# A change to a kernel

A Trainium2 kernel in raw Bass. Each change is traced through the code before it is run; then its result is given, and at the end why.

## The inputs

From the reference program:

~~~python
D_MODEL = 1024
BATCH = 1
SEQ = 1024
DEPTH = 1
D_MIX = D_MODEL
D_A = D_MIX // 2
D_B = D_MIX - D_A
CHUNK = 128
H_A = 4
HD_A = D_A // H_A
H_B = 4
HD_B = D_B // H_B
CONV_W = 31
D_FF = 4 * D_MODEL
IN_COLS = 2 * D_A + 2 * D_B
EPS = 1e-6
DEPTH_2 = 2
N_A_LAYERS = DEPTH_2 // 2
N_B_LAYERS = DEPTH_2 - N_A_LAYERS
QB = 128
DA_HEAD_DIM = 64
DA_HEADS = D_MODEL // (2 * DA_HEAD_DIM)
DA_QK = DA_HEADS * 2 * DA_HEAD_DIM
DA_V = DA_HEADS * 2 * DA_HEAD_DIM
DA_IN = 2 * DA_QK + DA_V + DA_V
LAMBDA_INIT = tuple(0.8 - 0.6 * math.exp(-0.3 * l) for l in range(N_A_LAYERS))
SB_HEAD_DIM = 64
SB_HEADS = D_MODEL // SB_HEAD_DIM
SB_W = SB_HEADS * SB_HEAD_DIM
SB_IN = SB_W + SB_W
ROPE_THETA = 500000.0
ROT_DIM = DA_HEAD_DIM // 4
RMS_EPS = 1e-6
_drawn_inputs = setup_inputs
def setup_inputs(seed=0):
    out = dict(first_inputs(seed))
    for name, value in second_inputs(seed + 1).items():
        if name != "x":
            out[name + "_2"] = value
    return out
def setup_inputs(seed=0):
    import zlib
    import numpy as np
    out = dict(_drawn_inputs(seed))
    spreads = {}
    factors = {'sgu_ln_g': 3.856,
     'sgu_ln_b': 8.0,
     'conv_ln_b': 4.939,
     'a_norm_2': 4.021,
     'a_q_norm_2': 8.0,
     'a_k_norm_2': 8.0,
     'a_lq1_2': 7.542,
     'a_lk1_2': 5.4,
     'a_lk2_2': 4.772,
     'a_subln_2': 6.245,
     'kv_norm_2': 7.005,
     'b_norm_2': 7.102}
    for name, (base, spread) in spreads.items():
        noise = np.random.default_rng([zlib.crc32(name.encode()), seed]).standard_normal(out[name].shape)
        drawn = base * np.exp(spread * noise) if base else spread * noise
        out[name] = __import__('jax').numpy.asarray(drawn.astype(out[name].dtype))
    for name, factor in factors.items():
        out[name] = (out[name] * factor).astype(out[name].dtype)
    return out
~~~

## The kernel

This version passes the check below. Parts that the changes do not touch are left out, as marked.

~~~python
import math
from contextlib import ExitStack
import concourse.bass as bass
from concourse import mybir
F32 = mybir.dt.float32
F16 = mybir.dt.float16
BF16 = mybir.dt.bfloat16
I32 = mybir.dt.int32
ALU = mybir.AluOpType
ACT = mybir.ActivationFunctionType
AX = mybir.AxisListType
P = 128
S = 1024
D = 1024
NT = S // P
# ... lines 16 to 31 left out
    def up(self, *key, by=1):
        self.n += by
        self.value[key] = self.n
        return self.sem, by
    def at(self, *key):
        return self.sem, self.value.get(key, 1)
    def last(self):
        return self.sem, self.n
class Nothing:
    def then_inc(self, sem, by):
        return self
class Program:
    def __init__(self, engine=None):
        self.engine, self.passed = engine, {}
    def wait_ge(self, sem, value):
        if sem and self.passed.get(sem.name, 0) < value:
            self.passed[sem.name] = value
            if self.engine:
                self.engine.wait_ge(sem, value)
# ... lines 51 to 64 left out
    def tensor_tensor(self, *a):
        return self.engine.tensor_tensor(*a) if self.engine else Nothing()
    def tensor_scalar(self, *a):
        return self.engine.tensor_scalar(*a) if self.engine else Nothing()
    def scalar_tensor_tensor(self, out, in0, scalar, in1, op0, op1):
        if not self.engine:
            return Nothing()
        return self.engine.scalar_tensor_tensor(out=out, in0=in0, scalar=scalar, in1=in1, op0=op0, op1=op1)
# ... lines 73 to 76 left out
    def tensor_reduce(self, *a, **k):
        return self.engine.tensor_reduce(*a, **k) if self.engine else Nothing()
    def reciprocal(self, *a):
        return self.engine.reciprocal(*a) if self.engine else Nothing()
# ... lines 81 to 86 left out
class Banks:
    def __init__(self, ps):
        self.aps = [ps[:, 512 * i:512 * i + 512] for i in range(8)]
        self.turn, self.place, self.held, self.before, self.emptied = 0, {}, {}, {}, {}
    def again(self):
        self.turn, self.held = 0, {}
    def take(self, key, among=range(8)):
        i = among[self.turn % len(among)]
        self.turn += 1
        return self.take_at(key, i)
    def take_at(self, key, i):
        self.place[key], self.before[key] = i, self.held.get(i)
        self.held[i] = key
        return self.aps[i]
    def ap(self, key):
        return self.aps[self.place.get(key, 0)]
    def empty(self, keys, signal, *mark):
        up = signal.up(*mark)
        for key in keys:
            self.emptied[key] = signal.last()
        return up
# ... lines 108 to 115 left out
TILES += [("w_kv_2", 512 * _c, 0) for _c in range(4)] + [("b_w_in_2", 512 * _c, 0) for _c in range(4)]
TILES += [("b_w_out_2", 0, 0), ("b_w_out_2", 512, 0)]
# ... lines 118 to 135 stand in the diff
        def sb(name, shape, dt=F32):
            return ctx.enter_context(nc.sbuf_tensor(name, shape, dt))
        signals = {}
        def sig(name):
            if name not in signals:
                signals[name] = Signal(ctx.enter_context(nc.semaphore("s_" + name)))
            return signals[name]
# ... lines 143 to 162 left out
        PB = sb("PB", [P, 256])
        qg, kg, subln = PB[:, 0:64], PB[:, 64:128], PB[:, 128:256]
# ... lines 165 to 173 left out
        orr = sb("orr", [P, 16])
        epst = sb("epst", [P, 1])
        PS = ctx.enter_context(nc.psum_tensor("PS", [P, 4096], F32))
        banks = Banks(PS)
# ... lines 178 to 182 left out
        def col(i, n=1):
            return scl[:, i:i + n]
# ... lines 185 to 188 left out
        def w_scale(i, j=0):
            return col(51 + 2 * (i % 3) + j)
# ... lines 191 to 248 left out
        SQ2 = R2[:, 0:4096].rearrange("p (k n) -> p k n", k=8)
# ... lines 250 to 263 left out
        GG = R0[:, :].rearrange("p (t d) -> p t d", t=8)
# ... lines 265 to 267 left out
        X3 = view_kt(R3)
# ... lines 269 to 276 left out
        taps_order = ([(0, w) for w in range(1, 7)]
# ... lines 278 to 283 stand in the diff
        q_units = [(c, t) for c in range(2) for t in range(4)] + [(c, t) for c in range(2) for t in range(4, 8)]
        qk_units = [(0, c, t) for c, t in q_units] + [(1, c, t) for c in range(2) for t in range(NT)]
        da_groups = [(i, range(h, h + n)) for i in range(NT) for n in [(4, 2, 1, 1, 1, 1, 1, 1)[i]]
                     for h in range(0, 8, n)]
        da_first = sum(i < 4 for i, _ in da_groups)
# ... lines 289 to 325 left out
        def tensor(e):
            full = sig("bank_full")
            def product_t(i, m, n, rhs, key, bank=None, ready=None):
# ... lines 329 to 365 left out
            def spread(*key):
                b = banks.take(("spread",) + key)
                e.wait_ge(*sig("diagonal").at(*key))
                e.wait_ge(*banks.free(("spread",) + key))
                e.matmul(b, ones[:, :], dg[:, :, :].rearrange("p t q -> p (t q)"),
                         start=True, stop=True).then_inc(*full.up("spread", *key))
# ... lines 372 to 501 left out
            def up(c):
                for z, (mi, n) in enumerate(half_first):
                    if c == 0 and z == 1:
                        sums("norm2", 1)
                    if c == 0 and z == 2:
                        spread("norm2", 1)
                    product_t(UP[c], mi, n, h_rhs, ("up", c, mi, n), ready=h_ready("norm2", n))
# ... lines 509 to 517 left out
                up(c)
# ... lines 519 to 529 stand in the diff
                b = banks.take(("qt", u))
                e.wait_ge(*sig("rotated").at(u))
                e.wait_ge(*banks.free(("qt", u)))
                for h in range(4):
                    mm = e.transpose(b[:, 128 * h:128 * h + 128], qkb(u)[:, 128 * h:128 * h + 128], ident[:, :])
                mm.then_inc(*full.up("qt", u))
            for u, (which, c, t) in enumerate(qk_units):
                if u == 1:
                    sums("final", 1)
                if u == 2:
                    spread("a_norm_2", 1)
# ... lines 541 to 558 stand in the diff
                    at = 512 * g + 128 * k
                    mm = e.transpose(b[:, 128 * k:128 * k + 128], GG[:, i, at:at + 128], ident[:, :])
                mm.then_inc(*full.up("ot", i, g))
            e.wait_ge(*sig("constants").at("mask_q"))
            e.wait_ge(*sig("bank_dve").at("qt", 31))
# ... lines 564 to 593 left out
            for u in range(N + 3):
# ... lines 595 to 611 left out
                    mm.then_inc(*full.up("pva", i, hs[-1]))
# ... lines 613 to 630 stand in the diff
                        sums("kv_norm_2", 1)
                    if c == 0 and z == 2:
                        spread("kv_norm_2", 1)
                    product_t(32 + c, mi, n, h_rhs, ("k2", c, mi, n), ready=h_ready("kv_norm_2", n))
# ... lines 635 to 658 left out
            def scores(groups):
                items = []
# ... lines 661 to 738 left out
        def vector(e):
            full, step = sig("bank_full"), sig("dve_step")
            def measure(i):
                e.wait_ge(*sig("raw1" if i == 1 else "raw").at(i))
                e.tensor_reduce(w_col(i, 0), w_raw(i), AX.X, ALU.max,
                                apply_absolute_value=True).then_inc(*sig("w_peak").up(i))
            def power(inv, f, top, bits=14):
                e.tensor_scalar(inv, top, TINY, 2.0 ** -bits, ALU.max, ALU.mult).then_inc(*step.up())
                e.wait_ge(*step.last())
                e.tensor_scalar(inv.bitcast(I32), inv.bitcast(I32), EXPONENT, None,
                                ALU.bitwise_and).then_inc(*step.up())
                e.wait_ge(*step.last())
# ... lines 751 to 769 stand in the diff
            def h_scale(i, norm):
                at = NORM[norm]
                scale(i, HINV[:, at:at + 1])
            def inverse(name, n):
                e.wait_ge(*sig("root").at(name, n))
                e.reciprocal(rs[:, 4 * n:4 * n + 4], st[:, 4 * n:4 * n + 4]).then_inc(*step.up())
            def diagonal(before, key, r):
                e.wait_ge(*step.last())
                if before:
                    e.wait_ge(*full.at("spread", *before))
                e.tensor_tensor(dg[:, :, :], ident[:, :].rearrange("p (o q) -> p o q", o=1).broadcast_to([P, 4, P]),
                                rs[:, r:r + 4].rearrange("p (t o) -> p t o", o=1).broadcast_to([P, 4, P]),
                                ALU.mult).then_inc(*sig("diagonal").up(*key))
            def normalize(name, n, X, raw, ks=range(8)):
# ... lines 784 to 798 left out
            def residual(X, k, n, key, i, j=0):
                e.wait_ge(*full.at(*key))
                e.wait_ge(*sig("w_scale").at(i, j))
                x = X[:, k, cols512(n)]
                e.scalar_tensor_tensor(x, banks.ap(key), w_scale(i, j), x, ALU.mult,
                                       ALU.add).then_inc(*banks.empty([key], sig("bank_dve"), *key))
# ... lines 805 to 936 left out
                e.tensor_scalar(g, g, col(118 + j), None, ALU.mult).then_inc(*sig("qk_gains").up(j))
# ... lines 938 to 1098 left out
                e.tensor_tensor(st[:, 16 + c:20 + c], st[:, 16 + c:20 + c], banks.ap(("sums", "final", n))[:, 4:8],
                                ALU.mult).then_inc(*banks.empty([("sums", "final", n)], sig("bank_dve"), "final", n))
# ... lines 1101 to 1104 left out
            def final_h(n, ks):
                normalize("a_norm_2", n, XT, lambda k: SQF[n][:, k, :], ks)
# ... lines 1107 to 1113 left out
                    e.scalar_tensor_tensor(tokens4(x), tokens4(x), gain("final_g", k), tokens4(b), ALU.mult,
                                           ALU.mult).then_inc(*up_)
# ... lines 1116 to 1118 left out
            e.wait_ge(*full.at("spread", "norm2", 1))
# ... lines 1120 to 1128 left out
                    split_f(7)
                down(key, j + 1)
# ... lines 1131 to 1142 stand in the diff
            def qk_norm(u):
# ... lines 1144 to 1165 stand in the diff
                e.tensor_tensor(qk_dst(u, 1), banks.ap(key).rearrange("p (h q) -> p h q", h=4), qk_dst(u, 0),
                                ALU.subtract).then_inc(*banks.empty([key], sig("bank_dve"), *key))
            for u in range(32):
                if u == 1:
                    final_factors(1)
                    diagonal(("final_g", 0), ("a_norm_2", 1), 12)
                if u in (2, 3):
                    final_h(1, range(4 * u - 8, 4 * u - 4))
# ... lines 1174 to 1194 stand in the diff
                e.wait_ge(*sig("o_rs").at(i // 4))
                e.tensor_tensor(o3, o3, r3, ALU.mult).then_inc(*sig("o_gated_dve").up(i))
            def finish_start(bt4):
                l1, m = l_sum(0, 4 * bt4, 0, 32), oss2[:, 32 * bt4:32 * bt4 + 32]
                e.wait_ge(*sig("exp").at(da_first - 1 if bt4 == 0 else len(da_groups) - 1, 1))
                e.tensor_tensor(l1, l1, l1, ALU.mult).then_inc(*step.up())
                e.wait_ge(*step.last())
                e.wait_ge(*sig("o_sum").at(4 * bt4 + 3, 1))
# ... lines 1203 to 1222 stand in the diff
                c, m = sides[0], da_scale(u, sides[0])
                if len(sides) == 2:
# ... lines 1225 to 1233 left out
                e.tensor_reduce(out, z, AX.X, ALU.max, negate=True).then_inc(*step.up())
                e.wait_ge(*step.last())
# ... lines 1236 to 1238 left out
            for u in range(N + 4):
# ... lines 1240 to 1260 left out
                if 3 <= u < N + 3 and da_groups[u - 3][1][-1] % 4 == 3:
# ... lines 1262 to 1266 left out
                    e.wait_ge(*sig("gg_gain").at(i))
                    e.wait_ge(*sig("o_square").at(i, g))
                    e.tensor_tensor(gg, banks.ap(("pva", i, g)), gg, ALU.mult).then_inc(
                        *banks.empty([("pva", i, g)], sig("o_out"), i, g))
                    e.tensor_reduce(oss2[:, c0:c0 + 4], sqb.rearrange("p (h e) -> p h e", h=4), AX.X,
# ... lines 1272 to 1308 stand in the diff
                        inverse("kv_norm_2", 1)
                        diagonal(("kv_norm_2", 0), ("kv_norm_2", 1), 4)
# ... lines 1311 to 1327 left out
            for c in range(2):
# ... lines 1329 to 1337 left out
                e.wait_ge(*step.last())
                e.tensor_scalar(nsc[:, c:c + 1], zsc[:, c:c + 1], -1.0, None, ALU.mult).then_inc(*sig("zsc").up(c))
# ... lines 1340 to 1348 stand in the diff
                    key = ("gt", i, g)
# ... lines 1350 to 1353 left out
            def gate_factor(i):
                e.wait_ge(*sig("g_top").at(i))
                power(col(63 + i), col(40 + i), col(32 + i)).then_inc(*sig("g_factor").up(i))
            N = len(sb_groups)
            for u in range(N + 3):
                if u < N:
# ... lines 1360 to 1362 left out
                    for x in range(n):
# ... lines 1364 to 1369 stand in the diff
                        g = hs[-1] // 8
                        gg = GG[:, i, cols512(g)]
                        e.wait_ge(*full.at("pvb", i, hs[-1]))
                        e.wait_ge(*sig("bank_act").at("g2", i, 1))
                        e.tensor_tensor(gg, banks.ap(("pvb", i, g)), gg, ALU.mult).then_inc(
                            *banks.empty([("pvb", i, g)], sig("g_gated"), i, g))
                if u < N:
# ... lines 1377 to 1380 left out
                    e.wait_ge(*step.last())
                    e.tensor_tensor(eb, eb, ec, ALU.mult).then_inc(*sig("joined_b").up(u))
                if u >= 3 and sb_groups[u - 3][1][-1] == 15:
                    i = sb_groups[u - 3][0]
                    e.wait_ge(*sig("g_gated").at(i, 1))
                    e.tensor_reduce(col(24 + i), GG[:, i, :], AX.X, ALU.max,
                                    apply_absolute_value=True).then_inc(*sig("g_peak").up(i))
# ... lines 1388 to 1407 left out
        def scalar(e):
            full = sig("bank_full")
            def convert(i):
# ... lines 1411 to 1421 left out
            def feed(i, use):
                if (i, use) in CONVERT:
                    convert(CONVERT[i, use])
# ... lines 1425 to 1432 left out
            def root(name, n):
                e.wait_ge(*full.at("sums", name, n))
                e.wait_ge(*sig("constants").at("eps"))
                e.activation(st[:, 4 * n:4 * n + 4], banks.ap(("sums", name, n))[:, 0:4], ACT.Sqrt, bias=epst[:, 0:1],
                             scale=1.0 / D).then_inc(*banks.empty([("sums", name, n)], sig("root"), name, n))
            def normalize(name, n, raw, ks=range(8), ready=None):
                if ready:
                    e.wait_ge(*ready)
                for k in ks:
                    e.wait_ge(*sig("h_raw").at(name, n, k))
                    e.copy(HT[:, 4 * n:4 * n + 4, 0, k, :], tokens4(raw(k))).then_inc(*sig("h_high").up(name, n, k))
# ... lines 1444 to 1615 left out
            def split_f(c):
                e.wait_ge(*sig("ff_factor").at(c))
                e.wait_ge(*(full.at("down", c - 2, 7, 1) if c > 1 else full.at("out", 1, 1, 1, 3)))
                for n in range(2):
                    e.activation(FH[c % 2][:, 0, :, cols512(n)], FT[:, :, cols512(n)], ACT.Copy,
                                 scale=col(114 + c % 2)).then_inc(*sig("f_high").up(c, n))
            def final_roots(n):
                c = 4 * n
                e.wait_ge(*full.at("sums", "final", n))
                e.activation(st[:, c:c + 4], banks.ap(("sums", "final", n))[:, 0:4], ACT.Sqrt, bias=epst[:, 0:1],
                             scale=1.0 / D).then_inc(*sig("final_root").up(n))
                e.wait_ge(*sig("bank_dve").at("final", n))
                e.activation(st[:, 8 + c:12 + c], st[:, 16 + c:20 + c], ACT.Sqrt, bias=epst[:, 0:1],
                             scale=1.0 / D).then_inc(*sig("final_root2").up(n))
            def final_h(n, ks):
                normalize("a_norm_2", n, lambda k: SQF[n][:, k, :], ks, full.at("up", 7, 3, 1))
# ... lines 1632 to 1640 left out
            for j, key in enumerate(ff_end[0]):
                if j == 1:
                    split_f(7)
                feed(DOWN[6], j + 1)
            e.wait_ge(*sig("final_gains").at())
            for j, key in enumerate(ff_end[1]):
# ... lines 1647 to 1656 stand in the diff
            e.wait_ge(*full.at("spread", "mix", 1, 3))
            e.wait_ge(*sig("v_norm").at(NT - 1))
            e.dma_start(rope, A["c_rope"].rearrange("(t p) f -> p t f", p=P)).then_inc(*sig("rope_in").up(by=16))
# ... lines 1660 to 1666 stand in the diff
                    e.wait_ge(*sig("qk_sum").at(u - 1))
                e.activation(sqb, banks.ap(key), ACT.Square, scale=w_scale(i)).then_inc(*sig("qk_square").up(u))
                e.wait_ge(*sig("qk_sum").at(u))
                e.activation(orr[:, 0:8], oss[:, 0:8], ACT.Sqrt, bias=epst[:, 0:1], scale=1.0 / 64).then_inc(
                    *sig("qk_root").up(u))
            def qk_high(u):
                e.wait_ge(*full.at("qt", u))
                which, c, t = qk_units[u]
                if which:
                    e.wait_ge(*sig("h_low").at("a_norm_2", 1, 7))
                e.copy(qk_dst(u, 0), banks.ap(("qt", u)).rearrange("p (h q) -> p h q", h=4)).then_inc(
                    *sig("qk_high").up(u))
            def spill():
                e.wait_ge(*sig("final_x").at(0, 7))
                e.wait_ge(*sig("final_x").at(1, 7))
                e.dma_start(xs, R1[:, :]).then_inc(*sig("spilled").up(by=16))
            for u in range(32):
                if u == 1:
                    final_roots(1)
                if u in (2, 3):
                    final_h(1, range(4 * u - 8, 4 * u - 4))
# ... lines 1688 to 1707 stand in the diff
                    e.wait_ge(*full.at("gg", t, 1))
                    e.wait_ge(*sig("w_scale").at(28 + c, 0))
                    e.activation(GG[:, t, cols512(c)], banks.ap(key), ACT.Silu, scale=w_scale(28 + c)).then_inc(
# ... lines 1711 to 1720 stand in the diff
                    e.wait_ge(*sig("o_rs").at(0))
                e.activation(st[:, 32:64], oss2[:, 32 * bt4:32 * bt4 + 32], ACT.Sqrt, scale=1.0 / P).then_inc(*sig("o_root").up(bt4))
# ... lines 1723 to 1747 left out
            for u in range(N + 4):
# ... lines 1749 to 1762 left out
                if u == da_first + 5:
# ... lines 1764 to 1784 stand in the diff
                        root("kv_norm_2", 1)
                    if c == 0 and z in (2, 3):
                        normalize("kv_norm_2", 1, lambda k: SQ2n[:, k, :], range(4 * z - 8, 4 * z - 4),
# ... lines 1788 to 1790 left out
            e.wait_ge(*sig("bank_dve").at("ao", 1, 3, 1))
            e.dma_start(xs2, R3[:, 0:8192]).then_inc(*sig("spilled2").up(by=16))
            for t in range(NT):
                for c in range(2):
                    feed(34 + c, t + 1)
                    if (t, c) == (0, 0):
                        e.wait_ge(*sig("h_low").at("kv_norm_2", 1, 7))
# ... lines 1798 to 1815 left out
            for t in range(NT):
                for c in range(2):
                    key = ("g2", t, c)
                    e.wait_ge(*full.at("g2", t, 1))
# ... lines 1820 to 1826 stand in the diff
                for g in range(2):
                    key = ("gt", i, g)
                    e.activation(HT[:, i, 0, 4 * g:4 * g + 4, :], banks.ap(key).rearrange("p (k q) -> p k q", k=4),
                                 ACT.Copy, scale=col(40 + i)).then_inc(*sig("g_high").up(i, g))
            def turned(v, part):
                if 0 <= v < N and part < len(sb_halves(v)):
# ... lines 1833 to 1837 left out
                    e.copy(AT2[v % 2][:, at:at + n], banks.ap(("tb", v, s))[:, 0:n]).then_inc(
# ... lines 1839 to 1844 stand in the diff
                    e.wait_ge(*full.at("zb", u))
# ... lines 1846 to 1848 left out
                    e.activation(by_head(EC[u % 3], u), sb_scores(u), ACT.Sigmoid, scale=nsc[:, g:g + 1]).then_inc(
                        *sig("one_minus").up(u))
                turned(u - 2, 1)
                if u < N:
                    if u >= 4:
                        e.wait_ge(*full.at("tb", u - 4, 1))
                    e.activation(by_head(EB[u % 4], u), sb_scores(u), ACT.Sigmoid, scale=zsc[:, g:g + 1]).then_inc(
# ... lines 1856 to 1859 left out
            for c in range(2):
                for t in range(NT):
# ... lines 1862 to 1866 left out
                    e.activation(OUT[t][:, cols512(c)], banks.ap(key), ACT.Copy,
                                 scale=col(96 + 2 * t + c)).then_inc(*banks.empty([key], sig("bank_act"), *key))
                    if (c, t) == (0, 3):
                        convert(41)
        def gpsimd(e):
            def across(top, peak):
                return e.partition_all_reduce(top, peak, P, bass.bass_isa.ReduceOp.max)
            def measure(i):
                e.wait_ge(*sig("w_peak").at(i))
                across(w_col(i, 1), w_col(i, 0)).then_inc(*sig("w_top").up(i))
# ... lines 1877 to 1879 left out
            def feed(i, use):
                if (i, use) in MEASURE:
                    measure(MEASURE[i, use])
            def add_square(name, n, k):
# ... lines 1884 to 1904 left out
            def up(c):
                for z in range(8):
                    feed(UP[c], z + 1)
                e.wait_ge(*sig("ff_peak").at(c))
                across(col(121 + c % 2), col(112 + c % 2)).then_inc(*sig("ff_top").up(c))
# ... lines 1910 to 1917 left out
            for j, key in enumerate(ff_end[1]):
                feed(DOWN[7], j + 1)
                add_square("final", 0, j)
            for j, key in enumerate(ff_end[2]):
                feed(DOWN[key[1]], j % 8 + 9)
# ... lines 1923 to 1952 stand in the diff
                e.tensor_tensor(gg, gg, subln.rearrange("p (o e) -> p o e", o=1).broadcast_to([P, 8, P]),
                                ALU.mult).then_inc(*sig("gg_gain").up(t))
            def finish_tile(i):
                r3 = rs[:, 32 + 8 * (i % 4):40 + 8 * (i % 4)].rearrange("p (h o) -> p h o", o=1).broadcast_to([P, 8, P])
                o3 = GG[:, i, :].rearrange("p (h e) -> p h e", h=8)
# ... lines 1958 to 1976 stand in the diff
            for t in range(NT):
                for c in range(2):
                    feed(34 + c, t + 1)
# ... lines 1980 to 1983 left out
            for i in range(NT):
                e.wait_ge(*sig("g_peak").at(i))
                across(col(32 + i), col(24 + i)).then_inc(*sig("g_top").up(i))
# ... lines 1987 to 2066 left out
    row, col = i[:, None], i[None, :]
# ... lines 2068 to 2095 left out
~~~

## The check

Each version is built for the chip and then run in the instruction-level simulator with its race detector on. The run must end, and the outputs must be finite and agree with the reference within bounds. A version can fail by a data race, a semaphore race, a deadlock, NaN or inf, wrong values, a read of memory that it has not written, or a refusal by the build. The simulator fills memory that was never written with NaN and refuses most reads of bytes that still belong to an earlier tile.

## Change 1, to the kernel above

~~~diff
--- before.py
+++ after.py
@@ -118,18 +118,22 @@
 UP = [6, 7, 9, 11, 13, 15, 17, 19]
 DOWN = [8, 10, 12, 14, 16, 18, 20, 21]
 MEASURE, CONVERT = {}, {}
-for _i in range(6, 38):
+for _i in range(7, 38):
     if _i not in (28, 29):
         MEASURE[_i, 1], CONVERT[_i, 2] = _i + 2, _i + 2
-for _i, _at in ((21, 9), (23, 5), (31, 5), (35, 8)):
+for _i, _at in ((21, 9), (23, 5), (35, 8)):
     del CONVERT[_i, 2]
     CONVERT[_i, _at] = _i + 2
 del MEASURE[35, 1]
 MEASURE[35, 3] = 37
-MEASURE[29, 8] = CONVERT[29, 8] = 30
-del MEASURE[6, 1], CONVERT[6, 2]
+for _i in (7, 8, 30, 31):
+    del MEASURE[_i, 1], CONVERT[_i, 2]
 CONVERT[6, 5] = 7
 MEASURE[7, 1], CONVERT[7, 2], MEASURE[7, 6], CONVERT[7, 7] = 8, 8, 9, 9
+MEASURE[8, 6], CONVERT[8, 8] = 10, 10
+MEASURE[30, 7], CONVERT[30, 8], MEASURE[31, 4], CONVERT[31, 5] = 32, 32, 33, 33
+LOW = {(_i, _at + 1): _j for (_i, _at), _j in CONVERT.items() if (_i, _at) != (35, 8) and (_i, _at) != (30, 8)}
+LOW[36, 1], LOW[31, 1] = 37, 32
 def block_kernel(nc, A):
     ctx = ExitStack()
     with ctx:
@@ -278,6 +282,7 @@
                       + [(m, w) for w in range(1, TAPS - 6) for m, w in ((0, w + 6), (1, w))]
                       + [(1, w) for w in range(TAPS - 6, TAPS)]
                       + [(m, w) for m in (2, 3) for w in range(1, TAPS)])
+        ao_order = [(c, n, mi) for c in range(2) for n in range(2) for mi in range(4)]
         out_order = [(n, c, mi) for n in range(2) for c in range(2) for mi in range(4)]
         half_first = [(mi, n) for n in range(2) for mi in range(4)]
         tile_first = [(mi, n) for mi in range(4) for n in range(2)]
@@ -519,11 +524,11 @@
             for key in ff_end[0] + ff_end[1]:
                 down(key)
             for j, key in enumerate(ff_end[2]):
-                if j == 2:
+                if j == 6:
                     sums("final", 0)
-                if j == 3:
+                if j == 7:
                     spread("a_norm_2", 0)
-                if j == 6:
+                if j == 11:
                     spread("final_g", 0)
                 down(key)
             def qk_turn(u):
@@ -541,18 +546,18 @@
                 if u == 5:
                     spread("final_g", 1)
                 product_n(22 + 2 * which + c, t, ("qk", u), ready=h_ready("a_norm_2", t // 4))
-                if u > 1:
-                    qk_turn(u - 2)
+                if u > 2:
+                    qk_turn(u - 3)
             for c in range(2):
                 for t in range(NT):
                     product_n(26 + c, t, ("vv", c, t))
-                    if c == 0 and t < 2:
-                        qk_turn(30 + t)
+                    if c == 0 and t < 3:
+                        qk_turn(29 + t)
             for t in range(NT):
                 for c in range(2):
                     product_n(28 + c, t, ("gg", t, c))
-            def finish_turn(i, g, bank):
-                b = banks.take_at(("ot", i, g), bank)
+            def finish_turn(i, g, bank=None):
+                b = banks.take(("ot", i, g)) if bank is None else banks.take_at(("ot", i, g), bank)
                 e.wait_ge(*sig("o_gated_pool").at(i) if i < 4 or i == 7 else sig("o_gated_dve").at(i))
                 e.wait_ge(*banks.free(("ot", i, g)))
                 for k in range(4):
@@ -613,18 +618,17 @@
                 turn_a(u - 2, 1)
                 for x in {N: range(4), N + 1: range(4, 8)}.get(u, ()):
                     finish_turn(x // 2, x % 2, x % 6)
-            for n in range(2):
-                for j, (c, mi) in enumerate([(c, mi) for c in range(2) for mi in range(4)]):
-                    if n == 0 and j == 4:
-                        for i in range(4, 8):
-                            finish_turn(i, 0, 2 * i - 8)
-                            finish_turn(i, 1, 2 * i - 7)
-                    if n == 1 and j == 2:
-                        sums("kv_norm_2", 0)
-                    if n == 1 and j == 3:
-                        spread("kv_norm_2", 0)
-                    e.wait_ge(*sig("bank_dve").at("ot", 4 * n + 3, 1))
-                    product_t(30 + c, mi, n, h_rhs, ("ao", c, mi, n))
+            for z, (c, n, mi) in enumerate(ao_order):
+                if z in (2, 3):
+                    for i in (2 * z, 2 * z + 1):
+                        finish_turn(i, 0)
+                        finish_turn(i, 1)
+                if z == 13:
+                    sums("kv_norm_2", 0)
+                if z == 14:
+                    spread("kv_norm_2", 0)
+                e.wait_ge(*sig("bank_dve").at("ot", 4 * n + 3, 1))
+                product_t(30 + c, mi, n, h_rhs, ("ao", c, mi, n))
             for c in range(2):
                 for z, (mi, n) in enumerate(half_first if c == 0 else tile_first):
                     if c == 0 and z == 1:
@@ -751,19 +755,23 @@
                 return e.reciprocal(f, inv)
             def low_half(high, low, src, f):
                 return e.scalar_tensor_tensor(low, src, f, high, ALU.mult, ALU.subtract)
-            def convert(i):
+            def factor(i):
                 e.wait_ge(*sig("w_top").at(i))
                 power(w_inv(i), w_col(i, 2), w_col(i, 1)).then_inc(*sig("w_factor").up(i))
+            def convert(i):
+                factor(i)
                 convert_low(i)
             def convert_low(i):
                 e.wait_ge(*sig("w_high").at(i))
                 s = w_slot(i)
                 low_half(s[:, 0:4096], s[:, 4096:8192], w_raw(i), w_col(i, 2)).then_inc(*sig("weight").up(i))
             def feed(i, use):
+                if (i, use) in LOW:
+                    convert_low(LOW[i, use])
                 if (i, use) in MEASURE:
                     measure(MEASURE[i, use])
                 if (i, use) in CONVERT:
-                    convert(CONVERT[i, use])
+                    factor(CONVERT[i, use])
             def scale(i, inv, j=0):
                 e.wait_ge(*sig("weight").at(i))
                 e.tensor_tensor(w_scale(i, j), w_inv(i), inv, ALU.mult).then_inc(*sig("w_scale").up(i, j))
@@ -1131,12 +1139,12 @@
             for j, key in enumerate(ff_end[1]):
                 down(key, j + 1)
             for j, key in enumerate(ff_end[2]):
-                if j == 2:
+                if j == 6:
                     final_factors(0)
                     diagonal(("norm2", 1), ("a_norm_2", 0), 8)
-                if j in (3, 4):
-                    final_h(0, range(4 * j - 12, 4 * j - 8))
-                if j == 6:
+                if 7 <= j < 11:
+                    final_h(0, range(2 * j - 14, 2 * j - 12))
+                if j == 11:
                     final_x(0)
                 down(key, j % 8 + 9)
             g3 = lambda a: a.rearrange("p (g d) -> p g d", g=8)
@@ -1144,22 +1152,23 @@
                 which, c, t = qk_units[u]
                 i, q = 22 + 2 * which + c, qkb(u)
                 key = ("qk", u)
-                feed(i, t + 1)
+                gn = (qg, kg)[which].rearrange("p (o d) -> p o d", o=1).broadcast_to([P, 8, 64])
                 if t == 0:
                     h_scale(i, "a_norm_2")
                 e.wait_ge(*sig("w_scale").at(i, 0))
+                e.wait_ge(*full.at(*key))
+                if u >= 4:
+                    e.wait_ge(*full.at("qt", u - 4))
+                if u >= 16:
+                    e.wait_ge(*sig("spilled").at())
+                e.scalar_tensor_tensor(g3(q), g3(banks.ap(key)), w_scale(i), gn, ALU.mult, ALU.mult).then_inc(*step.up())
                 e.wait_ge(*sig("qk_square").at(u))
                 e.tensor_reduce(oss[:, 0:8], g3(sqb), AX.X, ALU.add).then_inc(*sig("qk_sum").up(u))
                 e.wait_ge(*sig("qk_root").at(u))
                 e.reciprocal(orr[:, 8:16], orr[:, 0:8]).then_inc(*step.up())
                 e.wait_ge(*step.last())
-                if u >= 4:
-                    e.wait_ge(*full.at("qt", u - 4))
-                if u >= 16:
-                    e.wait_ge(*sig("spilled").at())
-                e.scalar_tensor_tensor(g3(q), g3(banks.ap(key)), w_scale(i),
-                                       orr[:, 8:16].rearrange("p (g o) -> p g o", o=1).broadcast_to([P, 8, 64]),
-                                       ALU.mult, ALU.mult).then_inc(*banks.empty([key], sig("bank_dve"), *key))
+                e.tensor_tensor(g3(q), g3(q), orr[:, 8:16].rearrange("p (g o) -> p g o", o=1).broadcast_to([P, 8, 64]),
+                                ALU.mult).then_inc(*banks.empty([key], sig("bank_dve"), *key))
             def qk_low(u):
                 key = ("qt", u)
                 e.wait_ge(*sig("qk_high").at(u))
@@ -1174,21 +1183,31 @@
                 if u == 5:
                     final_x(1)
                 qk_norm(u)
-                if u > 1:
-                    qk_low(u - 2)
+                if u > 2:
+                    qk_low(u - 3)
+                which, c, t = qk_units[u]
+                feed(22 + 2 * which + c, t + 1)
             for c in range(2):
                 for t in range(NT):
                     feed(26 + c, t + 1)
-                    if c == 0 and t < 2:
-                        qk_low(30 + t)
+                    if c == 0 and t < 3:
+                        qk_low(29 + t)
                     if t == 0:
                         h_scale(26 + c, "a_norm_2")
             for t in range(NT):
                 if t == 0:
                     h_scale(28, "a_norm_2")
                     h_scale(29, "a_norm_2")
-            measure(30)
-            convert(30)
+                    measure(30)
+                if t == 2:
+                    factor(30)
+                if t == 3:
+                    convert_low(30)
+                e.wait_ge(*sig("gg_gain").at(t))
+                e.tensor_reduce(col(32 + t), GG[:, t, :], AX.X, ALU.max, apply_absolute_value=True).then_inc(*step.up())
+            e.wait_ge(*step.last())
+            e.tensor_reduce(col(123), col(32, 8), AX.X, ALU.max).then_inc(*sig("o_peak").up())
+            measure(31)
             def finish_tile(i):
                 r3 = rs[:, 32 + 8 * (i % 4):40 + 8 * (i % 4)].rearrange("p (h o) -> p h o", o=1).broadcast_to([P, 8, P])
                 o3 = GG[:, i, :].rearrange("p (h e) -> p h e", h=8)
@@ -1203,20 +1222,16 @@
                 e.scalar_tensor_tensor(m, l1, EPS * P, m, ALU.mult, ALU.add).then_inc(*sig("o_mean").up(bt4))
                 e.wait_ge(*sig("o_root").at(bt4))
                 e.reciprocal(rs[:, 32:64], st[:, 32:64]).then_inc(*sig("o_rs").up(bt4))
-            def finish_top(i):
-                e.wait_ge(*(sig("o_gated_pool").at(i) if i < 4 or i == 7 else sig("o_gated_dve").at(i)))
-                e.tensor_reduce(col(18 + i % 4), GG[:, i, :], AX.X, ALU.max,
-                                apply_absolute_value=True).then_inc(*step.up())
-            def finish_end(bt4):
+            def finish_factor():
+                e.wait_ge(*sig("o_top").at())
+                e.tensor_scalar(col(124), col(124), math.sqrt(P), None, ALU.mult).then_inc(*step.up())
                 e.wait_ge(*step.last())
-                e.tensor_reduce(col(123), col(18, 4), AX.X, ALU.max).then_inc(*sig("o_peak").up(bt4))
-                e.wait_ge(*sig("o_top").at(bt4))
-                power(col(61 + bt4), col(125 + bt4), col(124)).then_inc(*sig("o_factor").up(bt4))
+                power(col(61), col(125), col(124)).then_inc(*sig("o_factor").up())
             def finish_low(i, g):
                 key = ("ot", i, g)
                 e.wait_ge(*sig("o_high").at(i, g))
                 low_half(HT[:, i, 0, 4 * g:4 * g + 4, :], HT[:, i, 1, 4 * g:4 * g + 4, :],
-                         banks.ap(key).rearrange("p (k q) -> p k q", k=4), col(125 + i // 4)).then_inc(
+                         banks.ap(key).rearrange("p (k q) -> p k q", k=4), col(125)).then_inc(
                     *banks.empty([key], sig("bank_dve"), *key))
             def top(u, sides):
                 n, w = len(da_groups[u][1]), width(da_groups[u][0])
@@ -1272,37 +1287,33 @@
                                     ALU.add).then_inc(*sig("o_sum").up(i, g))
                 if u == da_first + 5:
                     finish_start(0)
-                if u in (da_first + 8, da_first + 10, da_first + 12, da_first + 13):
-                    finish_top({8: 0, 10: 1, 12: 2, 13: 3}[u - da_first])
-                if u == da_first + 15:
-                    finish_end(0)
+                if u == da_first + 8:
+                    finish_factor()
+                if u == da_first + 9:
+                    factor(31)
                 for x in {N: range(4), N + 1: range(4, 8)}.get(u, ()):
                     finish_low(x // 2, x % 2)
-            measure(31)
-            convert(31)
             finish_start(1)
             for i in (4, 5, 6):
                 finish_tile(i)
-            for i in (7, 4, 5, 6):
-                finish_top(i)
-            finish_end(1)
-            for n in range(2):
-                for j, (c, mi) in enumerate([(c, mi) for c in range(2) for mi in range(4)]):
-                    if n == 0 and j == 4:
-                        for i in range(4, 8):
-                            finish_low(i, 0)
-                            finish_low(i, 1)
-                    if n == 1 and j == 2:
-                        inverse("kv_norm_2", 0)
-                        diagonal(("final_g", 1), ("kv_norm_2", 0), 0)
-                    feed(30 + c, 4 * n + mi + 1)
-                    if mi == 0:
-                        scale(30 + c, col(61 + n), n)
-                    if (n, j) == (0, 0):
-                        e.wait_ge(*sig("x_back").at())
-                    residual(X3, 4 * c + mi, n, ("ao", c, mi, n), 30 + c, n)
-                    if n == 1 and 3 <= j < 7:
-                        normalize("kv_norm_2", 0, X3, lambda k: SQ2[:, k, :], range(2 * j - 6, 2 * j - 4))
+            for z, (c, n, mi) in enumerate(ao_order):
+                if z in (2, 3):
+                    for i in (2 * z, 2 * z + 1):
+                        finish_low(i, 0)
+                        finish_low(i, 1)
+                if z == 4:
+                    convert_low(31)
+                if z == 13:
+                    inverse("kv_norm_2", 0)
+                    diagonal(("final_g", 1), ("kv_norm_2", 0), 0)
+                if z % 8 == 0:
+                    scale(30 + c, col(61))
+                if z == 0:
+                    e.wait_ge(*sig("x_back").at())
+                residual(X3, 4 * c + mi, n, ("ao", c, mi, n), 30 + c)
+                feed(30 + c, z % 8 + 1)
+                if z >= 14:
+                    normalize("kv_norm_2", 0, X3, lambda k: SQ2[:, k, :], range(4 * z - 56, 4 * z - 52))
             for c in range(2):
                 for z, (mi, n) in enumerate(half_first if c == 0 else tile_first):
                     if c == 0 and z == 1:
@@ -1340,9 +1351,8 @@
             h_scale(38, "b_norm_2")
             h_scale(39, "b_norm_2")
             measure(40)
-            convert(40)
+            factor(40)
             e.wait_ge(*sig("mask_in").at())
-            e.wait_ge(*full.at("g2", NT - 1, 1))
             e.tensor_copy(maskb[:, :], OV[:, 2048:2176]).then_inc(*sig("constants").up("mask_s"))
             def gate_low(i):
                 for g in range(2):
@@ -1364,6 +1374,8 @@
                         back = EC[u % 3][:, w * x + 1:w * x + w][:, ::-1]
                         scan = e.tensor_tensor_scan(back, back, back, 1.0, ALU.mult, ALU.bypass)
                     scan.then_inc(*step.up())
+                if u == 6:
+                    convert_low(40)
                 if u >= 3:
                     i, hs = sb_groups[u - 3]
                     if hs[-1] % 8 == 7:
@@ -1647,10 +1659,10 @@
                 feed(DOWN[7], j + 1)
                 square("final", 0, j, XT, sig("bank_dve").at(*key))
             for j, key in enumerate(ff_end[2]):
-                if j == 2:
+                if j == 6:
                     final_roots(0)
-                if j in (3, 4):
-                    final_h(0, range(4 * j - 12, 4 * j - 8))
+                if 7 <= j < 11:
+                    final_h(0, range(2 * j - 14, 2 * j - 12))
                 feed(DOWN[key[1]], j % 8 + 9)
                 if j >= 8:
                     square("final", 1, j - 8, XT, sig("bank_dve").at(*key))
@@ -1660,7 +1672,6 @@
             def qk_square(u):
                 which, c, t = qk_units[u]
                 i, key = 22 + 2 * which + c, ("qk", u)
-                feed(i, t + 1)
                 e.wait_ge(*full.at(*key))
                 e.wait_ge(*sig("w_scale").at(i, 0))
                 if u:
@@ -1688,20 +1699,22 @@
                 if u == 8:
                     spill()
                 qk_square(u)
-                if u > 1:
-                    qk_high(u - 2)
+                if u > 2:
+                    qk_high(u - 3)
+                which, c, t = qk_units[u]
+                feed(22 + 2 * which + c, t + 1)
             for c in range(2):
                 for t in range(NT):
                     feed(26 + c, t + 1)
-                    if c == 0 and t < 2:
-                        qk_high(30 + t)
+                    if c == 0 and t < 3:
+                        qk_high(29 + t)
                     e.wait_ge(*sig("spilled").at())
                     e.wait_ge(*full.at("vv", c, t))
                     e.wait_ge(*sig("w_scale").at(26 + c, 0))
                     e.activation(VV[:, t, cols512(c)], banks.ap(("vv", c, t)), ACT.Copy, scale=w_scale(26 + c)).then_inc(
                         *banks.empty([("vv", c, t)], sig("bank_act"), "vv", c, t))
             for t in range(NT):
-                if t == NT - 1:
+                if t == 3:
                     convert(30)
                 for c in range(2):
                     key = ("gg", t, c)
@@ -1711,10 +1724,10 @@
                         *banks.empty([key], sig("bank_act"), *key))
             def finish_high(i, g):
                 key = ("ot", i, g)
-                e.wait_ge(*sig("o_factor").at(i // 4))
+                e.wait_ge(*sig("o_factor").at())
                 e.wait_ge(*full.at("ot", i, 1))
                 e.activation(HT[:, i, 0, 4 * g:4 * g + 4, :], banks.ap(key).rearrange("p (k q) -> p k q", k=4),
-                             ACT.Copy, scale=col(125 + i // 4)).then_inc(*sig("o_high").up(i, g))
+                             ACT.Copy, scale=col(125)).then_inc(*sig("o_high").up(i, g))
             def finish_root(bt4):
                 e.wait_ge(*sig("o_mean").at(bt4))
                 if bt4:
@@ -1764,21 +1777,20 @@
                     finish_root(0)
                 for x in {N: range(4), N + 1: range(4, 8)}.get(u, ()):
                     finish_high(x // 2, x % 2)
+            finish_root(1)
             convert(31)
-            finish_root(1)
-            for n in range(2):
-                for j, (c, mi) in enumerate([(c, mi) for c in range(2) for mi in range(4)]):
-                    if n == 0 and j == 4:
-                        for i in range(4, 8):
-                            finish_high(i, 0)
-                            finish_high(i, 1)
-                    if n == 1 and j == 2:
-                        root("kv_norm_2", 0)
-                    feed(30 + c, 4 * n + mi + 1)
-                    square("kv_norm_2", n, j, X3, sig("bank_dve").at("ao", c, mi, n))
-                    if n == 1 and 3 <= j < 7:
-                        normalize("kv_norm_2", 0, lambda k: SQ2[:, k, :], range(2 * j - 6, 2 * j - 4),
-                                  full.at("ao", 1, 3, 0))
+            for z, (c, n, mi) in enumerate(ao_order):
+                if z in (2, 3):
+                    for i in (2 * z, 2 * z + 1):
+                        finish_high(i, 0)
+                        finish_high(i, 1)
+                if z == 13:
+                    root("kv_norm_2", 0)
+                square("kv_norm_2", n, 4 * c + mi, X3, sig("bank_dve").at("ao", c, mi, n))
+                feed(30 + c, z % 8 + 1)
+                if z >= 14:
+                    normalize("kv_norm_2", 0, lambda k: SQ2[:, k, :], range(4 * z - 56, 4 * z - 52),
+                              full.at("ao", 1, 3, 0))
             for c in range(2):
                 for z, (mi, n) in enumerate(half_first if c == 0 else tile_first):
                     if c == 0 and z == 1:
@@ -1820,7 +1832,6 @@
                     e.wait_ge(*sig("w_scale").at(38 + c, 0))
                     e.activation(GG[:, t, cols512(c)], banks.ap(key), ACT.Silu, scale=w_scale(38 + c)).then_inc(
                         *banks.empty([key], sig("bank_act"), *key))
-            convert(40)
             def gate_high(i):
                 e.wait_ge(*sig("g_factor").at(i))
                 e.wait_ge(*full.at("gt", i, 1))
@@ -1839,6 +1850,8 @@
                         *banks.empty([("tb", v, s)], sig("turned_b"), v, s))
             N = len(sb_groups)
             for u in range(N + 2):
+                if u == 6:
+                    convert(40)
                 if u < N:
                     i, hs = sb_groups[u]
                     g, held = hs[0] // 8, [("zb", u, q) for q in range(0, len(hs) * sb_pitch(i), 512)]
@@ -1923,30 +1936,26 @@
                 if j >= 8:
                     add_square("final", 1, j - 8)
             g3 = lambda a: a.rearrange("p (g d) -> p g d", g=8)
-            e.wait_ge(*sig("qk_gains").at(1))
             for u, (which, c, t) in enumerate(qk_units):
-                feed(22 + 2 * which + c, t + 1)
                 q = qkb(u)
-                gn = (qg, kg)[which].rearrange("p (o d) -> p o d", o=1).broadcast_to([P, 8, 64])
                 e.wait_ge(*sig("bank_dve").at("qk", u))
-                e.tensor_tensor(g3(q), g3(q), gn, ALU.mult).then_inc(*sig("pool_step").up())
                 cc = rope[:, t, 0:16].rearrange("p (o d) -> p o d", o=1).broadcast_to([P, 8, 16])
                 ns = rope[:, t, 16:24].rearrange("p (o d) -> p o d", o=1).broadcast_to([P, 8, 8])
                 sn = rope[:, t, 24:32].rearrange("p (o d) -> p o d", o=1).broadcast_to([P, 8, 8])
                 r3 = lambda i: rp[:, i, :].rearrange("p (g d) -> p g d", g=8)
-                e.wait_ge(*sig("pool_step").last())
                 e.wait_ge(*sig("rope_in").at())
                 e.tensor_tensor(r3(0), g3(q)[:, :, 0:16], cc, ALU.mult)
                 e.tensor_tensor(r3(1)[:, :, 0:8], g3(q)[:, :, 8:16], ns, ALU.mult)
                 e.tensor_tensor(r3(1)[:, :, 8:16], g3(q)[:, :, 0:8], sn, ALU.mult).then_inc(*sig("pool_step").up())
                 e.wait_ge(*sig("pool_step").last())
                 e.tensor_tensor(g3(q)[:, :, 0:16], r3(0), r3(1), ALU.add).then_inc(*sig("rotated").up(u))
+                feed(22 + 2 * which + c, t + 1)
             for c in range(2):
                 for t in range(NT):
                     feed(26 + c, t + 1)
             e.wait_ge(*sig("constants").at("subln"))
             for t in range(NT):
-                if t == NT - 1:
+                if t == 1:
                     measure(30)
                 gg = GG[:, t, :].rearrange("p (h e) -> p h e", h=8)
                 e.wait_ge(*sig("bank_act").at("gg", t, 1))
@@ -1958,19 +1967,15 @@
                 e.wait_ge(*sig("o_rs").at(i // 4))
                 e.wait_ge(*sig("o_out").at(i, 1))
                 e.tensor_tensor(o3, o3, r3, ALU.mult).then_inc(*sig("o_gated_pool").up(i))
-            def finish_peak(bt4):
-                e.wait_ge(*sig("o_peak").at(bt4))
-                across(col(124), col(123)).then_inc(*sig("o_top").up(bt4))
+            e.wait_ge(*sig("o_peak").at())
+            across(col(124), col(123)).then_inc(*sig("o_top").up())
+            measure(31)
             for i in range(4):
                 finish_tile(i)
-            finish_peak(0)
-            measure(31)
             finish_tile(7)
-            finish_peak(1)
-            for n in range(2):
-                for j, (c, mi) in enumerate([(c, mi) for c in range(2) for mi in range(4)]):
-                    feed(30 + c, 4 * n + mi + 1)
-                    add_square("kv_norm_2", n, j)
+            for z, (c, n, mi) in enumerate(ao_order):
+                add_square("kv_norm_2", n, 4 * c + mi)
+                feed(30 + c, z % 8 + 1)
             for c in range(2):
                 for z in range(8):
                     feed(32 + c, z + 1)
~~~

### Trace

1. Hunks in order.
   - Schedule tables: `MEASURE`/`CONVERT` are re-timed, and a new `LOW` splits the weight conversion.
   - `ao_order` is added.
   - Tensor: final sums/spreads move to j=6/7/11, `qk_turn` lags by 3, `finish_turn` takes rotating banks, and the ao loop is reordered.
   - Vector: `factor`/`convert_low` are split. `qk_norm` reads its bank earlier and folds in `gn`. The gate peak goes to col 32..39 and 123, one `o_factor` uses col 124/125/61, and the ao loop is reordered. Weight 40's low half moves to u=6, and a g2 wait before `maskb` is dropped.
   - Scalar: matching moves, with `convert(30)`, `(31)` and `(40)` relocated.
   - Pool: the gain multiply and one `pool_step` wait go, and `measure(30)`/`(31)` move.

2. Tables: does any low half lack a use that calls it?
   - CONVERT (6,5)=7 gives LOW (6,6); (7,2)=8 gives (7,3); (7,7)=9 gives (7,8); (8,8)=10 gives (8,9).
   - (21,9)=23 gives (21,10), and the down feed uses j%8+9, which reaches 16.
   - (23,5)=25 gives (23,6), at u=13.
   - (30,8)=32 is excluded and re-entered as (31,1). (31,5)=33 gives (31,6). (35,8)=37 becomes (36,1).
   - Weights 30, 31 and 40 have direct `convert_low` calls.
   - `LOW` is tested before `CONVERT` in `feed`, and its keys put each low one use after its factor. Every printed key is reachable.

3. Final norm: j=6 sums, j=7 spread, j=7..10 `range(2*j-14, 2*j-12)` = 0-1, 2-3, 4-5, 6-7, j=11 `final_g`. Vector and scalar use the same numbers. Squares of half 1 still start at j=8, after the sums at j=6. This closes.

4. Weight 30: is there a cycle?
   - Vector measures at t=0. Pool reduces at t=1, needing only that peak and gg tile 0.
   - Vector runs `factor(30)` at t=2. Scalar converts at t=3 after gg tiles 0..2, and vector takes the low half at t=3.
   - Each wait points to an earlier step, so there is no cycle.
   - Weight 31: vector measures, pool reduces before `finish_tile(0)`, the factor is at da_first+9, scalar converts after `finish_root(1)`, and the low half is at z=4. This also runs forward.

5. Single output factor: col 32..39 are written under `step`, vector waits `step.last`, then reduces to 123. Pool writes 124 and signals `o_top`, and vector waits for that before multiplying by sqrt(128). A head of 128 values divided by its RMS has magnitude at most sqrt(128), so gate peak times sqrt(P) is a true bound. Both halves then use col 125 and 61, and `scale(30 + c, col(61))` signals index 0, which `residual` waits for. Values stay bounded.

6. ao loop: z=0..3 is (c0,n0), 4..7 (c0,n1), 8..11 (c1,n0), 12..15 (c1,n1).
   - At z=2 four `ot` banks are taken for tiles 4,5; at z=3, four for 6,7. Counting from ao z=0 as take 1, the last `ot` is take 11, reusing the bank of take 3, `ot` 4,0. Vector empties that at z=2, before it needs tile 7.
   - z=4 waits for `bank_dve` ot(7,1), done at z=3.
   - Sums at z=13 follow the last n=0 square at z=11.
   - The normalise ranges at z=14,15 are 0-3 and 4-7, after the last n=0 product at z=11.
   - Whether the square accumulator serves both n at once lies in lines left out.

7. Lag 3 in qk: at u, vector waits qt u-4, which tensor issued at step u-1. Four q buffers cover this. `spilled` is still waited before the first write at u=16. The final three turns are 29, 30, 31 in all three engines. This closes.

8. `qk_norm` operand order: the STT writes q under `step`; reciprocal is also under `step`; `wait_ge(*step.last())` precedes the in-place multiply. The RAW on q is covered. Gains qg and kg are vector's own earlier writes, many waited vector steps before.

9. Pool `rp`: the removed wait used to separate the add at u from the next write of `rp`. Now r3(0) at u+1 follows on the same engine with `bank_dve` between. The write lands on each core's own partitions, which that core read earlier in its own order; the Trainium skill says a core starts N+1 after its share of N. The hazard it names is reading another core's partitions, which does not arise.

10. `qk_norm` PSUM access. Before, vector read the qk bank only after `qk_square`. Now vector waits `w_scale` and `full.at("qk", u)`, then runs `scalar_tensor_tensor(g3(q), g3(banks.ap(key)), ...)`; only afterwards does it wait `qk_square`.
    - Scalar waits the same `full` and `w_scale`, plus `qk_sum(u-1)` when u is nonzero, then runs `activation(sqb, banks.ap(key), ACT.Square, ...)`.
    - Does anything order the two? For u=0 there is no `qk_sum` wait: both sit on the same two conditions and start together. For u=10, `qk_sum(9)` comes from vector before STT(10), so it does not hold Square(10) behind STT(10). For u=31 it is the same.
    - No line orders scalar's read against vector's read of one 2 KiB bank on all 128 partitions.
    - The Trainium skill's PSUM page says ScalarE and VectorE on one bank and quadrant at once raise `PSUM_COLLISION`, reads against reads included, with wrong data for the readers. The release with `banks.empty` is still after both reads, so reuse by tensor is safe; the simultaneous pair is not.

11. Weight 40: factor early, scalar converts at the start of u=6, vector takes the low half in u=6. Forward order. The dropped g2 wait guarded a copy into `maskb` whose source is still gated by `mask_in`; its other users are in lines left out.

12. Weighing: tables, banks, factor bound and waits close. The one pair left unordered on the printed lines is the scalar Square and vector STT reads of the same qk bank, met first at u=0. It is a bank conflict rather than a conflict of bytes, so a detector that follows writes only would let it through. If bank conflicts between readers are counted, the run should be reported there; this is the likeliest first failure, held with moderate confidence.

Verdict before the run: it fails with a data race (chance of passing: 47 in 100).

### Result

The version failed with a data race.

~~~text
PsumBankConflict: PSUM bank conflict (core 0): Activation READ(PS) and the earlier DVE READ(PS) both use PSUM bank 1, partitions 0-31, and nothing orders them: the earlier instruction is DVE instruction #837 and engine Activation is only synchronized with DVE instructions through #836.
Prior Instruction I-4028 : DVE TensorScalarPtr wait:S[s_bank_full]>=330 out=[dt.float32@R3_set+4096:[[8312, 128], [1, 512]]] in=[dt.float32@PS_set+512:[[4096, 128], [1, 512]], dt.float32@scl_set+53:[[128, 128], [1, 1]], dt.float32@PB_set:[[256, 128], [0, 8], [1, 64]]] op0=AluOpType.mult reverse0=False op1=AluOpType.mult reverse1=False apply_transpose=False is_tensor_scalar_addr=False is_scalar_tensor_tensor=True is_tensor_tensor_scan=False negate_second_output=False  update:S[s_dve_step]++1
Current Instruction I-797 : ACT Activation wait:S[s_w_scale]>=25 out=[dt.float32@OV_set+1024:[[2304, 128], [1, 512]]] in=[dt.float32@PS_set+512:[[4096, 128], [1, 512]], 0, dt.float32@scl_set+53:[[128, 128], [1, 1]], 0] func=ActivationFunctionType.Square  update:S[s_qk_square]++1
~~~

## Trying a fix

Step 10 found this. The message's DVE #837 is the `gn` multiply reading bank 1; the Activation `Square` is synchronized only through #836. The repair must order these readers. Moving vector's existing `qk_square` wait ahead keeps the gain folded and the change's schedule.

~~~diff
--- before.py
+++ after.py
@@ -1162,6 +1162,6 @@
                 if u >= 16:
                     e.wait_ge(*sig("spilled").at())
+                e.wait_ge(*sig("qk_square").at(u))
                 e.scalar_tensor_tensor(g3(q), g3(banks.ap(key)), w_scale(i), gn, ALU.mult, ALU.mult).then_inc(*step.up())
-                e.wait_ge(*sig("qk_square").at(u))
                 e.tensor_reduce(oss[:, 0:8], g3(sqb), AX.X, ALU.add).then_inc(*sig("qk_sum").up(u))
                 e.wait_ge(*sig("qk_root").at(u))
~~~

Scalar's square of unit `u` needs only the product, its scale and the previous `qk_sum`, all issued earlier, so the moved wait closes no cycle. Both bank reads still precede the release through `banks.empty`. The patch adds no semaphore count or space. The remaining risk is a fault hidden behind this one, most likely in the reordered `kv_norm_2` squares or the shared output factor, where helper lines are left out. Chance of passing: 72 in 100.

The patched version failed with a data race.

~~~text
RaceCondition: Single-core race (core 0)
WRITE(OV) without proper synchronization with prior op READ(OV) which is Pool instruction #90, but this WRITE is only synchronized with Pool instructions through #89.
Prior Instruction I-6536 :  PL TensorTensor wait:S[s_pool_step]>=1 out=[dt.float32@R3_set+4096:[[8312, 128], [64, 8], [1, 16]]] in=[dt.float32@OV_set+1536:[[2304, 128], [1, 128]], dt.float32@OV_set+1664:[[2304, 128], [1, 128]]] op=AluOpType.add  update:S[s_rotated]++1
Current Instruction I-6540 :  PL TensorTensor wait:S[s_bank_dve]>=210 out=[dt.float32@OV_set+1536:[[2304, 128], [1, 128]]] in=[dt.float32@R3_set+4608:[[8312, 128], [64, 8], [1, 16]], dt.float32@OV_set+1824:[[2304, 128], [0, 8], [1, 16]]] op=AluOpType.mult 
~~~

### A second try, on top of the first

The first fault is gone, and one that it hid now shows. Pool #90, the `rotated` addition, reads `r3(0)` and `r3(1)`. The next unit's multiplication overwrites `r3(0)` at OV_set+1536, synchronized only through #89. Its R3_set source advances from 4096 to 4608, the next q buffer. Change 1 removed the gain multiplication and the `pool_step` wait after it; that multiplication was issued behind the previous addition, so its count covered both. The `pool_step` wait left before the addition covers the multiplications, not the addition behind it, while `bank_dve` orders vector's q write. Step 9 took each core's own order as enough, which the detector refuses. A repair must order each addition before the next unit's first scratch write. Waiting for `rotated` of unit u-1 there covers all three writes without restoring the gain pass.

~~~diff
--- before.py
+++ after.py
@@ -1945,4 +1945,6 @@
                 r3 = lambda i: rp[:, i, :].rearrange("p (g d) -> p g d", g=8)
                 e.wait_ge(*sig("rope_in").at())
+                if u:
+                    e.wait_ge(*sig("rotated").at(u - 1))
                 e.tensor_tensor(r3(0), g3(q)[:, :, 0:16], cc, ALU.mult)
                 e.tensor_tensor(r3(1)[:, :, 0:8], g3(q)[:, :, 8:16], ns, ALU.mult)
~~~

Every scratch write now follows the previous addition's completion. That addition is earlier in Pool's own program and already increments `rotated`, so the wait adds no count, buffer or cycle, and unit 0 skips it. The vector reads repaired first stay ordered. The remaining risk lies later: the reordered attention output squares, the rotating `ot` banks, the shared factor and the dropped `g2` wait before `maskb`, which rest partly on left-out lines. Chance of passing: 66 in 100.

The patched version passed the check.

The passing run confirms both orders together: the Pool wait ran only on top of the first patch, and the patched version was not run on a chip. The patch cures both refusals. It gives up the bank read ahead of `qk_square` and lets no scratch write overlap the previous addition; the gain stays folded.

## Why change 1 failed

The Trainium skill's PSUM page decides the first fault: ScalarE and VectorE reading one bank and quadrant at once collide, mostly with wrong data for the readers. Before the change, the `qk_square` wait stood ahead of vector's bank read. The race detector decides the second: an overwrite on Pool must be ordered after the completion of Pool's earlier read; the wait after the gain multiplication gave that order.

The trace in hindsight. Step 10 decided the first failure, with the right pair and the right missing order. Step 9 saw the removed wait and passed it on the order within each core. That order holds for `rp` on a chip, since Pool cores count from the operand's start partition and these start at 0, but the detector asks for completion order and refused the write in the second run. So the Pool wait of the second try only meets the detector's demand, while the moved `qk_square` wait removes a collision that a chip would meet. So step 12's "The one pair left unordered" was false. Its "a detector that follows writes only would let it through" is settled: read pairs are reported. Steps 6 and 11 rested partly on left-out lines.

To carry over. When a VectorE read of a PSUM bank is moved ahead of a wait on ScalarE's completion, check that some other wait still orders the two engines' reads of that bank, because two reads at once in one bank and quadrant collide as well. When a Pool instruction and its wait are removed, check which overwrite of scratch that wait also ordered.
